# A change to a kernel

A Trainium2 kernel in raw Bass. Each change is traced through the code before it is run; then its result is given, and at the end why.

## The inputs

From the reference program:

~~~python
D_MODEL = 1024
BATCH = 1
SEQ = 512
DEPTH = 1
CTX_LEN = 256
GRID_W = 64
HEAD_DIM = 128
N_HEADS_GDN = 4
N_HEADS_RET = 4
W_GDN = N_HEADS_GDN * HEAD_DIM
W_RET = N_HEADS_RET * HEAD_DIM
MIX_WIDTH = W_GDN + W_RET
IN_COLS = 4 * W_GDN + 4 * N_HEADS_GDN + 4 * W_RET
CONV_K = 5
CHUNK = 64
D_FF = ((8 * D_MODEL + 3 * 256 - 1) // (3 * 256)) * 256
ROPE_THETA = 10000.0
ROPE_SEQ_PAIRS = 16
ROPE_ROW_PAIRS = 24
ROPE_COL_PAIRS = 24
HALF = HEAD_DIM // 2
NORM_EPS = 1e-6
DEPTH_2 = 2
D_CONV = D_MODEL
CONV_GROUPS = 8
SHORT_CONV_K = 3
D_RNN = D_MODEL
RNN_HEADS = 4
RNN_HEAD_DIM = D_RNN // RNN_HEADS
RNN_CONV_K = 4
LRU_C = 8.0
N_BRANCH = 2
D_FF_2 = 2816
D_IN = 3 * D_CONV + 2 * D_RNN + N_BRANCH * D_MODEL
SPLITS = (D_CONV, 2 * D_CONV, 3 * D_CONV, 3 * D_CONV + D_RNN, 3 * D_CONV + 2 * D_RNN)
ALPHA = (2.0 * DEPTH_2) ** 0.25
BETA = (8.0 * DEPTH_2) ** -0.25
LN_EPS = 1e-5
_drawn_inputs = setup_inputs
def setup_inputs(seed=0):
    out = dict(first_inputs(seed))
    for name, value in second_inputs(seed + 1).items():
        if name != "x":
            out[name + "_2"] = value
    return out
def setup_inputs(seed=0):
    import zlib
    import numpy as np
    out = dict(_drawn_inputs(seed))
    spreads = {}
    factors = {'gdn_norm_g': 3.252,
     'ret_norm_g': 2.932,
     'b_merge_2': 4.31,
     'rc_b_2': 3.503,
     'rg_b_2': 6.706}
    for name, (base, spread) in spreads.items():
        noise = np.random.default_rng([zlib.crc32(name.encode()), seed]).standard_normal(out[name].shape)
        drawn = base * np.exp(spread * noise) if base else spread * noise
        out[name] = jnp.asarray(drawn.astype(out[name].dtype))
    for name, factor in factors.items():
        out[name] = (out[name] * factor).astype(out[name].dtype)
    return out
~~~

## The kernel

This version passes the check below. Parts that the changes do not touch are left out, as marked.

~~~python
from contextlib import ExitStack, contextmanager
import numpy as np
import concourse.bass as bass
from concourse import mybir
F32 = mybir.dt.float32
F32R = mybir.dt.float32r
U8 = mybir.dt.uint8
ALU = mybir.AluOpType
ACT = mybir.ActivationFunctionType
P = 128
D = 1024
KT = D // P
CTX, LAT = 256, 512
TOK = CTX + LAT
H = 4
NC = TOK // P
NCC = CTX // P
FF = 2816
FT = FF // P
LAYERS = 2
# ... lines 21 to 23 left out
ALPHA = (2.0 * LAYERS) ** 0.25
LRU_C = 8.0
HSCALE = float(P) ** -0.5
TILES = 8
SLOTS, RAW = 4, 4
FIRST, BEHIND_SLOTS = 5, 3
N_PROJ = 7 * H + 1 + H
PARTS = 6
N_ADA = PARTS * KT
N_HEAD = N_PROJ
N_B1 = N_HEAD + KT + 2 * FT + FT
N_LAYER = 2 * 3 * FT + 3 * KT + 5 * H + 4 * KT + KT
N_CHUNKS = N_B1 + LAYERS * N_LAYER
N_STREAM = N_CHUNKS + SLOTS
# ... lines 38 to 52 left out
C_W = C_LAY + LAYERS * L_W
LAYER_STEPS = 156
SCRATCH = 1024
FAST_FROM, FAST_UNITS = 4, 18
FAST_CHUNKS = 2 * FAST_UNITS
PRODUCTS = 7
N_DONE = N_LAYER + 2 * FAST_UNITS * (PRODUCTS - 2)
N_HIGH = N_DONE + 2 * 3
# ... lines 61 to 66 stand in the diff
ITEMS += [("ab", 0)]
BEHIND = (2, 1, 1, 1, 2, 1, 0)
N_BEHIND = [BEHIND[i % 7] if i // 7 + 2 < PARTS else 0 for i in range(len(ITEMS))]
TURNS = {i: i // 7 + 2 for i in range(len(ITEMS)) if i % 7 == 6 and i // 7 + 2 < PARTS}
assert sum(N_BEHIND) == (PARTS - 2) * KT
DOWN = (4, 5, 6, 7, 0, 1, 3, 2)
MIXED = (0, 1, 3, 4, 5, 7, 6, 2)
FIRST_OUT = (4, 5, 6, 7, 0, 3, 1, 2)
SLICES = KT // 2
SQUARED = (0, 1, 4, 5, 2, 3, 6, 7)
HALF = LAT // 2
HALVES = (slice(0, HALF), slice(HALF, LAT))
class Norm:
    def __init__(self, order, last, moments, rows, second=None):
        self.order, self.last, self.lead = order, last, KT - last
# ... lines 82 to 86 left out
AFTER_DOWN = Norm(DOWN, 1, (6, 7), ((4, 2), (4, 5)), second=3)
AFTER_MERGE = Norm(MIXED, 3, (3, 6), ((4, 7), (4, 5)))
AFTER_FIRST = Norm(FIRST_OUT, 3, (6, 7), ((4, 3), (4, 5)))
STAT = (4, 5)
# ... lines 91 to 93 left out
LAYER_NORMS = (AFTER_DOWN, AFTER_MERGE, AFTER_DOWN)
UNITS = sum(n.units for n in LAYER_NORMS)
ADDS = sum(n.adds for n in LAYER_NORMS)
N_SP = NC * 8 + 8 + LAYERS * KT
class Tally:
    def __init__(self, start=0):
        self.base, self.k = start, 0
    def up(self, n=1):
        self.k += n
        return self.base + self.k
    @property
    def now(self):
        return self.base + self.k
@contextmanager
def rounds(engine, count, *pers):
    starts = [(t.base, t.k) for t, _ in pers]
# ... lines 110 to 117 left out
def layers(*pers):
    for i in range(LAYERS):
        for t, _ in pers:
            t.base, t.k = t.now, 0
        yield i
        for t, n in pers:
            assert i == LAYERS - 1 or t.k == n, (t.k, n)
def f32(ap):
    return ap.bitcast(F32)
def build(nc, x_in, stream, ada, params, consts, masks, rope, out):
    ctx = ExitStack()
    with ctx:
        base = 1152
        KB = 1024
# ... lines 132 to 136 left out
        acts = at("acts", 0, [P, 34, 2, LAT], F32R)
# ... lines 138 to 163 left out
        XO = 136 * KB
        X = at("X", XO, [P, KT, LAT])
# ... lines 166 to 172 left out
        plain_x = at("plain_x", 88 * KB, [P, KT, LAT])
# ... lines 174 to 234 left out
        s_first = [sem(f"first{i}") for i in range(FIRST)]
# ... lines 236 to 250 left out
        s_done = sem("done")
# ... lines 252 to 270 left out
        s_hh = sem("hh")
# ... lines 272 to 295 left out
        s_pre = sem("pre")
        s_pread = sem("pread")
        s_prm = sem("prm")
        s_prod = sem("prod")
# ... lines 300 to 320 left out
        s_silu = sem("silu")
# ... lines 322 to 324 left out
        s_sadd = sem("sadd")
# ... lines 326 to 341 left out
        s_xhi = sem("xhi")
        s_xl = [sem(f"xl{i}") for i in range(2)]
        s_xlo = sem("xlo")
        s_nrow = sem("nrow")
        s_xw = sem("xw")
# ... lines 347 to 381 left out
        sum_one, sum_two, sum_four = four(ps[4]), four(ps[5]), four(ps[6])
# ... lines 383 to 389 left out
        def _(sp):
# ... lines 391 to 412 left out
            split = Tally()
            part_n = 2 * KT
            for n in range(2, N_PROJ + 1):
# ... lines 416 to 425 left out
                if 2 <= n < 2 + len(ITEMS):
                    for _ in range(N_BEHIND[n - 2]):
# ... lines 428 to 431 left out
            for n in range(N_PROJ + 1, N_PROJ + 1 + -(N_PROJ + 1) % RAW):
                sp.wait_ge(s_lo, split.up())
                load_chunk(n, n % RAW)
            first = -(-(N_PROJ + 1) // RAW)
            count = N_STREAM // RAW - first
            with rounds(sp, count, (split, RAW)) as i:
                for s in range(RAW):
                    sp.wait_ge(s_lo, split.up())
                    load_chunk((i + first) * RAW + s, s)
            for n in range((first + count) * RAW, N_STREAM):
                sp.wait_ge(s_lo, split.up())
                load_chunk(n, n % RAW)
            for h, tokens in enumerate(HALVES):
                for k in range(KT):
                    sp.wait_ge(s_xw, 2 * KT * (3 * LAYERS + 1) + KT * h + k + 1)
                    sp.dma_start(out[:, k, tokens], X[:, k, tokens]).then_inc(s_res, 16)
            sp.wait_ge(s_res, 16 * (2 * KT + 1))
        @block.gpsimd
        def _(pool):
            hi = Tally()
            def low_part(slot):
                pool.wait_ge(s_hi, hi.up())
                for part in (slice(0, TILES // 2), slice(TILES // 2, TILES)):
                    last = nc.gpsimd.tensor_tensor(w_lo[:, slot, part, :], raw[:, slot % RAW, part, :],
                                                   f32(w_hi[:, slot, part, :]), ALU.subtract)
                last.then_inc(s_lo, 1)
# ... lines 458 to 464 left out
            with rounds(pool, N_PROJ // SLOTS, (hi, SLOTS)):
                for slot in range(SLOTS):
                    low_part(slot)
            for slot in range(SLOTS - 1 + N_PROJ % SLOTS):
                low_part(slot % SLOTS)
# ... lines 470 to 473 left out
            low_part((N_PROJ + SLOTS - 1) % SLOTS)
# ... lines 475 to 489 left out
            def low_parts(first, last):
                with rounds(pool, (last - first) // SLOTS, (hi, SLOTS)):
                    for j in range(SLOTS):
                        low_part((first + j) % SLOTS)
                for n in range(last - (last - first) % SLOTS, last):
                    low_part(n % SLOTS)
            sums, flo = Tally(), Tally()
            def third_of(gate, up):
                pool.wait_ge(s_raw[gate], loads[gate].now + 16)
                pool.wait_ge(s_raw[up], loads[up].now + 16)
                nc.gpsimd.tensor_tensor(third_sum[:, :, :], raw[:, up, low_half, :], raw[:, gate, low_half, :],
                                        ALU.subtract).then_inc(s_third_sum, 1)
                loads[gate].up(16)
                loads[up].up(16)
            def low_of(at, i, src):
                slot, tiles = half_slot(at, i)
                pool.wait_ge(s_hi, hi.now + i + 1)
                return nc.gpsimd.tensor_tensor(w_lo[:, slot, tiles, :], src, f32(w_hi[:, slot, tiles, :]), ALU.subtract)
            def operands(at, j, entry=None):
# ... lines 509 to 513 left out
                low_of(at, 0, raw[:, up, low_half, :]).then_inc(s_flo, 1)
                low_of(at, 2, third_sum[:, :, :]).then_inc(s_flo, 1)
                low_of(at, 4, raw[:, up, high_half, :]).then_inc(s_flo, 1)
                if entry is not None:
                    pool.wait_ge(s_cs, COPY_AT[entry] + 1)
                    for part in pieces:
                        nc.gpsimd.tensor_tensor(form_four[:, part, 1, :], fourth_sum[:, part, :],
                                                f32(form_four[:, part, 0, :]), ALU.subtract)
# ... lines 522 to 528 stand in the diff
                sums.up(4)
                loads = loads_before(at)
                operands(at, 0, ffn)
                n = at + FAST_CHUNKS
                with rounds(pool, FAST_UNITS // 2 - 1, (hi, 2 * PRODUCTS), (sums, 6), (flo, 6),
                            *((t, 16) for t in loads)):
                    for j in range(2):
                        operands(at, 1 - j)
                operands(at, 1)
# ... lines 538 to 544 stand in the diff
            slot = [0]
            n_hi, n_lo = Tally(), Tally()
            def chunk(outs):
                s = slot[0] % SLOTS
                slot[0] += 1
                pe.wait_ge(s_hi, n_hi.up())
                for k in range(TILES):
                    for o, xh, xl, start, stop in outs(k):
# ... lines 553 to 597 left out
            for j, k in enumerate(SQUARED[::2]):
# ... lines 599 to 609 left out
            def first_items():
                slots = [(slot[0] + i) % SLOTS for i in range(2)]
                slot[0] += 2
                for k in range(TILES):
                    pe.wait_ge(s_h1, k + 1)
                    for i, s in enumerate(slots):
# ... lines 616 to 623 left out
                    for i, s in enumerate(slots):
# ... lines 625 to 634 left out
                    elif k == 2:
# ... lines 636 to 638 left out
            for i, (kind, h) in enumerate(items + [(None, 0)] * 2):
                if kind:
                    if i >= 2:
                        pe.wait_ge(s_pread, i - 1)
                    L, C = ps[2 * (i % 2)], ps[2 * (i % 2) + 1]
# ... lines 644 to 652 left out
                    elif i > 1:
# ... lines 654 to 657 left out
                    for _ in range(N_BEHIND[i]):
# ... lines 659 to 759 left out
            def decay_rows(s):
                for d in range(2):
# ... lines 762 to 766 left out
                    row = NC * d + order[d][s]
# ... lines 768 to 864 left out
            def ret_sums(first):
                if first:
                    pe.wait_ge(s_hm, first)
                for h in (first, first + 1):
                    mm(ps[4 * (h % 2) + 2][:, :], ones[:, :], oret[:, h, :], start=True, stop=True).then_inc(s_hsum, 1)
            def ret_squares(first):
                pe.wait_ge(s_hrsq, first + 2)
# ... lines 872 to 982 left out
            def opening(banks, high, low, n, first=0, second=None):
# ... lines 984 to 990 left out
                for k in range(KT - 2):
                    pe.wait_ge(high, n.up())
# ... lines 993 to 1001 left out
                    pe.wait_ge(low, n.now)
# ... lines 1003 to 1017 left out
                for j in range(SLOTS):
                    for k in (KT - 2, KT - 1):
                        if j == 0:
                            pe.wait_ge(high, n.up())
                        high_high(j, k)
                        low_high(j, k)
                        if j == 0:
                            pe.wait_ge(low, n.now)
                        last = high_low(j, k)
                    last.then_inc(s_done, 1)
            def sums_so_far(norm, h, mean):
                tokens, bank = HALVES[h], ps[STAT[h]]
# ... lines 1030 to 1035 left out
            def sums_of_last(norm, h, mean):
                tokens, bank = HALVES[h], ps[STAT[h]]
# ... lines 1038 to 1048 left out
            def in_halves(norm, product, mean=True):
# ... lines 1050 to 1055 left out
                for i in range(norm.last):
                    pe.wait_ge(s_pre, before + (i + 1 if norm.second is None else 0))
                    product(1, i, None if i else first_sums).then_inc(s_done, 1)
            def opening_in_halves(norm, mean=True):
# ... lines 1060 to 1065 left out
                for h in range(2):
                    for k in range(KT):
                        pe.wait_ge(s_xhi, n_x.up())
                        for j in range(2):
                            if h == 0 and k == 0:
                                if j:
                                    pe.wait_ge(s_pre, n_pre.now + (norm.last - 1))
# ... lines 1073 to 1078 left out
                        pe.wait_ge(s_xlo, n_x.now)
# ... lines 1080 to 1101 left out
            def fast_unit(at, j):
                low = lambda k, x: acts[:, k, x, HALVES[0]]
# ... lines 1104 to 1106 left out
                first, second = (ps[2 * j][:, t] for t in HALVES)
# ... lines 1108 to 1110 left out
                for i in range(PRODUCTS):
                    s, tiles = half_slot(at, i)
# ... lines 1113 to 1136 left out
            def ffn(norm, fast_at, mean=True):
# ... lines 1138 to 1175 left out
                def down_one(q, n=TILES):
                    s = slot[0] % SLOTS
                    tiles = [(DOWN[4 + f // FT], f % FT) for f in range(TILES * q, TILES * q + n)]
# ... lines 1179 to 1199 left out
                def product(h, _, between=None):
                    out = ps[AFTER_DOWN.bank(KT - 1, h)][:, HALVES[h]]
                    for k in range(FT):
# ... lines 1203 to 1206 left out
                        hh, hl = acts[:, 8 + k, 0, HALVES[h]], acts[:, 8 + k, 1, HALVES[h]]
# ... lines 1208 to 1226 left out
            for l in layers(*tallies):
# ... lines 1228 to 1245 left out
                for h in range(H):
                    for j in range(2):
                        if h:
                            pe.wait_ge(s_xcf, n_mix["row"].up())
# ... lines 1250 to 1277 left out
                pe.wait_ge(s_xcf, n_mix["row"].now)
# ... lines 1279 to 1296 left out
        def _(act):
# ... lines 1298 to 1309 left out
            def done():
# ... lines 1311 to 1345 left out
            for i in range(n + 2):
                if i < n:
                    kind, h = items[i]
                    L, C = ps[2 * (i % 2)], ps[2 * (i % 2) + 1]
# ... lines 1350 to 1372 left out
                    elif kind in ROPED:
                        c, half = cbuf(i), (slice(0, P // 2), slice(P // 2, P))
                        parts = [(slice(0, CTX), C[:, 0:CTX]), (slice(CTX, TOK), L)] if kind == "rk" else [(slice(0, LAT), L)]
# ... lines 1376 to 1521 left out
            def head_operand(j):
                act.wait_ge(s_yf, j + 1)
                A(acts[:, j, 0, :], (oret if j < H else ogdn)[:, j % H, :], ACT.Copy).then_inc(s_mh, 1)
            for s in range(NC):
                both = [(d, order[d][s], 4 * d, gts[s % 2][d]) for d in range(2)]
                for lev in range(1, 7):
# ... lines 1528 to 1546 left out
                    if s < NC - 1:
                        k = ROWS_AT[s]
                        first = 1 if s >= NCC else 4
# ... lines 1550 to 1567 left out
            act.dma_start(X[:, :, :], x_in[:, :, CTX:TOK]).then_inc(s_res, 16)
# ... lines 1569 to 1578 left out
            pre, nrow, var, prod = (Tally() for _ in range(4))
            qadd, stat = Tally(KT // 2), Tally(1)
            def norm(n, b=None, mean=True, keep=False, ahead=(1,) * 5, result=False):
                A(epsc[:, 7:8], epsc[:, 0:1], ACT.Sqrt)
                first_add = qadd.now
                def square(i, tokens, adds):
                    act.wait_ge(s_pre, pre.up())
                    if adds:
                        act.wait_ge(s_qadd, first_add + adds)
                    A(tmp[i % 2][:, tokens], X[:, n.order[i], tokens], ACT.Square).then_inc(s_sqx, 1)
# ... lines 1589 to 1598 left out
                def tile(h, k):
                    row = ps[n.rows[h][k % 2]][:, 0:HALF]
# ... lines 1601 to 1603 left out
                    if not result:
                        A(acts[:, k, 0, HALVES[h]], row, kind, **shift).then_inc(s_xhi, 1)
                    A((plain_x if keep else X)[:, k, HALVES[h]], row, kind, **shift).then_inc(s_xw, 1)
# ... lines 1607 to 1639 left out
            def silu(j):
                A(tmp[0][:, :], ps[2 * j][:, :], ACT.Silu).then_inc(s_silu, 1)
            def hidden_high(unit):
                act.wait_ge(s_prod, 2 + prod.up())
                A(acts[:, bass.ds(unit + 8, 1), 0, :], tmp[1][:, :], ACT.Copy).then_inc(s_hh, 1)
# ... lines 1645 to 1650 left out
            def operand(at, j, i):
# ... lines 1652 to 1662 left out
                s, tiles = half_slot(at, i)
                A(w_hi[:, s, tiles, :], src, ACT.Copy).then_inc(s_hi, 1)
            def fast_unit(unit, j, formed):
                act.wait_ge(s_done, used.now + 2)
                A(first_copy, ps[2 * j][:, HALVES[0]], ACT.Copy).then_inc(s_cs, 1)
# ... lines 1668 to 1671 left out
                A(tmp[0][:, HALVES[1]], tmp[0][:, HALVES[1]], ACT.Silu).then_inc(s_silu, 1)
# ... lines 1673 to 1676 left out
                A(tmp[0][:, HALVES[0]], tmp[0][:, HALVES[0]], ACT.Silu).then_inc(s_silu, 1)
# ... lines 1678 to 1707 left out
            def ffn(fast_at):
# ... lines 1709 to 1721 left out
            for l in layers(*tallies):
# ... lines 1723 to 1726 left out
                for f in range(KT):
# ... lines 1728 to 1733 left out
                    A(acts[:, 8 + f, 0, :], mt[3][:, 0:LAT], ACT.Copy).then_inc(s_yah, 1)
                def split_row(h, j):
                    act.wait_ge(s_xcf, xcf.up())
                    A(acts[:, xcp(h, j), 0, :], xcb(h, j), ACT.Copy).then_inc(s_xch, 1)
                def split_h(h):
                    for j in range(2):
                        act.wait_ge(s_hg, hg.up())
                        A(acts[:, 16 + 2 * h + j, 0, :], geb(h, j), ACT.Copy).then_inc(s_ybh, 1)
# ... lines 1742 to 1804 left out
                for m in range(KT):
                    done()
                    act.wait_ge(s_merge, merge.now + merged(m))
                    A(acts[:, 24 + m, 0, :], tmp[2 + m % 2][:, :], ACT.Copy).then_inc(s_mh, 1)
# ... lines 1809 to 1817 left out
        def _(dve):
            V = nc.vector
            TT, TS, STT, CP = V.tensor_tensor, V.tensor_scalar, V.scalar_tensor_tensor, V.tensor_copy
# ... lines 1821 to 1833 left out
            for j, k in enumerate(SQUARED[::2]):
                dve.wait_ge(s_sqx, 2 * j + 2)
                TT(sqs[:, k, :], sqs[:, k, :], sqs[:, k + 1, :], ALU.add).then_inc(s_qadd, 1)
# ... lines 1837 to 1841 left out
            def part_cols(part, bank):
                dve.wait_ge(s_acol, SLICES + part - 2 + 1)
                m = slice(KT * part, KT * (part + 1))
                TT(mod[:, m, :], ps[bank][:, 0:2 * KT].rearrange("p (m v) -> p m v", v=2),
                   prm[:, C_ADAB + KT * part:C_ADAB + KT * (part + 1)].unsqueeze(2).to_broadcast([P, KT, 2]),
                   ALU.add).then_inc(s_part, 1)
# ... lines 1848 to 1869 left out
            parts = ((1, slice(0, CTX)), (0, slice(CTX, TOK)))
# ... lines 1871 to 1889 left out
            for i in range(n + 2):
# ... lines 1891 to 1894 left out
                if i < n and items[i][0] in CONV + ROPED:
# ... lines 1896 to 1911 left out
                    else:
# ... lines 1913 to 1918 left out
                        TT(dst[:, h, :], dst[:, h, :], c[:, 0:m], ALU.add).then_inc(s_roped, 1)
# ... lines 1920 to 1946 left out
            STT(v[1], v[0], -1.0, v[0], ALU.mult, ALU.max).then_inc(s_spa, 1)
# ... lines 1948 to 1982 left out
            TT(tok[:, 7, :], ps[7][:, 192:240], tok[:, 3, :], ALU.subtract).then_inc(s_g, 1)
# ... lines 1984 to 2093 left out
            def ret_centred(first):
                dve.wait_ge(s_hm, H)
                dve.wait_ge(s_hrsq, H)
                for h in (first, first + 1):
                    TT(oret[:, h, :], oret[:, h, :], hn[h], ALU.add).then_inc(s_hm, 1)
            def ret_variances(first):
                for h in (first, first + 1):
                    dve.wait_ge(s_hss, h + 1)
                    dve.wait_ge(s_hm2, h + 1)
                    STT(tmp[h][:, :], ps[4 * (h % 2) + 2][:, :], 1.0 / P, hm2[h], ALU.mult,
                        ALU.subtract).then_inc(s_hvar, 1)
            def head_result(j):
# ... lines 2106 to 2112 left out
                STT(src, src, gn, gate, ALU.mult, ALU.mult).then_inc(s_yf, 1)
            def head_low(j):
                dve.wait_ge(s_yf, j + 1)
                dve.wait_ge(s_mh, j + 2)
                TT(acts[:, j, 1, :], (oret if j < H else ogdn)[:, j % H, :], f32(acts[:, j, 0, :]),
                   ALU.subtract).then_inc(s_mlo, 1)
# ... lines 2119 to 2148 left out
            for s in range(NC):
# ... lines 2150 to 2183 left out
                for d, c, b, t in both:
                    if s < NC - 1:
                        dve.wait_ge(s_kv[d], s + 1)
                        for h in range(H):
# ... lines 2188 to 2190 left out
                            else:
                                last = STT(t[11][:, h, :], t[11][:, h, :], tok[:, 6, col:col + 1],
                                           ps[b + 3][:, h * P:(h + 1) * P], ALU.mult, ALU.add)
# ... lines 2194 to 2197 left out
                        dve.wait_ge(s_god[d], s - NCC + 1)
                        add_rows(s, d, c, ogdn, ps[b + 2]).then_inc(s_go[d], 1)
            head_low(1)
            for j in range(2, H):
                head_result(j)
                head_low(j)
            for j in range(H, 2 * H + 1):
                if j < 2 * H:
# ... lines 2206 to 2212 stand in the diff
                square = sqx.now
                dve.wait_ge(s_dve, step.now)
                def plus_residual(i, h, tokens):
                    k = n.order[i]
                    residual(k, ps[n.bank(i, h)], tokens).then_inc(s_pre, 1)
                    pre.up()
                def add_row(i, tokens):
                    if i > 1:
                        dve.wait_ge(s_sadd, sadd.now)
                    dve.wait_ge(s_pre, pre.now)
                    TT(s[:, tokens], X[:, n.order[0], tokens] if i == 1 else s[:, tokens], X[:, n.order[i], tokens],
                       ALU.add).then_inc(s_sadd, 1)
                    sadd.up()
                def add_square(i, unit, tokens):
# ... lines 2227 to 2229 left out
                    TT(q[:, tokens], tmp[0][:, tokens] if i == 1 else q[:, tokens], tmp[i % 2][:, tokens],
                       ALU.add).then_inc(s_qadd, 1)
# ... lines 2232 to 2240 left out
                for i in range(n.lead, KT):
                    dve.wait_ge(s_out, out_t.up())
                    plus_residual(i, 0, HALVES[0])
                    if rows and i < KT - 1:
                        add_row(i, HALVES[0])
                    add_square(i - 1, i - 1, HALVES[0] if i > n.lead else slice(0, LAT))
                def second_unit(j):
                    i = n.lead + j
                    dve.wait_ge(s_done, done.up(FT // 2 if n.last == 1 else 1))
                    plus_residual(i, 1, HALVES[1])
                    if rows and i < KT - 1:
                        add_row(i, HALVES[1])
                def second_square(j):
                    add_square(n.lead + j, n.lead + n.last + j, HALVES[1])
                def half(h, between):
                    tokens, stats, moments = HALVES[h], ps[STAT[h]], ps[n.moments[h]]
                    negative, factor = moments[:, 0:HALF], moments[:, HALF:LAT]
                    row = lambda k: ps[n.rows[h][k % 2]][:, 0:HALF]
                    centred = [None] * KT
# ... lines 2260 to 2271 stand in the diff
                        link(TS(negative, stats[:, 0:HALF], -1.0 / D, None, ALU.mult))
                        link(TS(tmp[0][:, tokens], stats[:, 0:HALF], -1.0 / D, None, ALU.mult))
                        link(TT(tmp[0][:, tokens], negative, tmp[0][:, tokens], ALU.mult))
                        STT(stats[:, HALF:LAT], stats[:, HALF:LAT], 1.0 / D, tmp[0][:, tokens], ALU.mult,
                            ALU.subtract).then_inc(s_var, 1)
                        centre(0)
                        centre(1)
                    between(-1)
                    dve.wait_ge(s_std, std.up())
# ... lines 2281 to 2295 stand in the diff
                def between(k):
                    if n.last == 1:
                        if k == 3:
                            second_unit(0)
                    elif k == -1:
                        second_unit(0)
                    elif k == 1:
                        second_unit(1)
                        second_square(0)
                    elif k == 4:
                        second_unit(2)
                        second_square(1)
# ... lines 2308 to 2313 stand in the diff
                if i == 0:
                    dve.wait_ge(s_done, done.up(FT // 2))
                elif i > 3:
                    dve.wait_ge(s_out, out_t.up())
            def plain_unit(unit, j):
                dve.wait_ge(s_hid, hid.now)
                dve.wait_ge(s_silu, silu.up())
                dve.wait_ge(s_done, done.up(2))
                TT(tmp[1][:, :], tmp[0][:, :], ps[2 * j + 1][:, :], ALU.mult).then_inc(s_prod, 1)
                dve.wait_ge(s_prod, 2 + prod.up())
                dve.wait_ge(s_hh, hh.up())
                TT(acts[:, bass.ds(unit + 8, 1), 1, :], tmp[1][:, :],
                   f32(acts[:, bass.ds(unit + 8, 1), 0, :]), ALU.subtract).then_inc(s_hid, 1)
                hid.up()
            cs, comb, sums = Tally(), Tally(2), Tally()
            def bank_sum(banks, x, tiles, subtracted):
                for i, total in enumerate(in_banks(banks)):
                    part = slice(tiles + KT // 4 * i, tiles + KT // 4 * (i + 1))
                    last = TT(total, x[:, part, HALVES[1]], subtracted(i, total), ALU.subtract)
                last.then_inc(s_sums, 1)
                sums.up()
            def bank_low(form, banks, high):
                dve.wait_ge(s_hi, high)
                for part, total in zip(pieces, in_banks(banks)):
                    last = TT(form[:, part, 1, :], total, f32(form[:, part, 0, :]), ALU.subtract)
                last.then_inc(s_slo, 1)
            def fast_hidden(ffn, x):
                at, hi = FAST_AT[ffn], Tally(HIGH_AT[ffn])
                loads = loads_before(at)
                def weight_sum(j, n):
                    gate, up = (at + 2 * j) % RAW, (at + 2 * j + 1) % RAW
                    if n == 0:
                        dve.wait_ge(s_raw[gate], loads[gate].up(16))
                        ins = TT(sum_one, raw[:, gate, low_half, :], raw[:, gate, high_half, :], ALU.add)
                    elif n == 1:
                        dve.wait_ge(s_raw[up], loads[up].up(16))
                        dve.wait_ge(s_sums, sums.now)
                        ins = TT(sum_two, sum_one, raw[:, up, low_half, :], ALU.subtract)
                    else:
                        dve.wait_ge(s_sums, sums.now)
                        ins = TT(sum_four, raw[:, up, high_half, :], sum_two, ALU.subtract)
                    ins.then_inc(s_sums, 1)
                    sums.up()
                def low_of(i, src):
                    s, tiles = half_slot(at, i)
                    dve.wait_ge(s_hi, hi.now + i + 1)
                    TT(w_lo[:, s, tiles, :], src, f32(w_hi[:, s, tiles, :]), ALU.subtract).then_inc(s_slo, 1)
                def fast_unit(unit, j, formed):
                    first, second = (ps[2 * j][:, t] for t in HALVES)
# ... lines 2363 to 2380 stand in the diff
                    if formed:
                        low_of(3, sum_one)
                    dve.wait_ge(s_done, products + 6)
                    TT(gate_one, third_out, second_sum, ALU.add).then_inc(s_comb, 1)
                    dve.wait_ge(s_hid, hid.now)
                    dve.wait_ge(s_silu, silu.up(2))
                    TT(tmp[1][:, HALVES[0]], gate_one, first, ALU.mult)
                    dve.wait_ge(s_done, products + 7)
                    TT(fourth, fourth, second_sum, ALU.add).then_inc(s_comb, 1)
                    dve.wait_ge(s_comb, added + 5)
                    TT(tmp[1][:, HALVES[1]], gate_two, fourth, ALU.mult).then_inc(s_prod, 1)
                    if formed:
                        low_of(6, sum_four)
                        hi.up(PRODUCTS)
                    dve.wait_ge(s_prod, 2 + prod.up())
                    dve.wait_ge(s_hh, hh.up())
                    TT(acts[:, bass.ds(unit + 8, 1), 1, :], tmp[1][:, :],
                       f32(acts[:, bass.ds(unit + 8, 1), 0, :]), ALU.subtract).then_inc(s_hid, 1)
                    for t, n in ((done, PRODUCTS), (comb, 5), (hid, 1)):
                        t.up(n)
                half = KT // 2
                early = lambda i, _: x[:, KT // 4 * i:KT // 4 * (i + 1), HALVES[0]]
                late = lambda i, _: x[:, KT // 4 * i:KT // 4 * (i + 1), HALVES[1]]
# ... lines 2404 to 2412 left out
                for part, total in zip(pieces, in_banks(4)):
                    last = TT(fourth_sum[:, part, :], x[:, half + part.start:half + part.stop, HALVES[0]], total,
                              ALU.subtract)
# ... lines 2416 to 2418 left out
                dve.wait_ge(s_slo, ffn * 3 * (FAST_UNITS + 1) + 3)
                for n in range(3):
                    weight_sum(0, n)
                plain_unit(FAST_FROM - 2, 0)
                low_of(1, sum_two)
                low_of(3, sum_one)
                plain_unit(FAST_FROM - 1, 1)
                low_of(6, sum_four)
                hi.up(PRODUCTS)
                cs.up()
                with rounds(dve, FAST_UNITS // 2 - 1, (done, 2 * PRODUCTS), (hi, 2 * PRODUCTS), (cs, 2),
                            (silu, 4), (comb, 10), (sums, 6), (prod, 2), (hid, 2), (hh, 2),
# ... lines 2431 to 2435 left out
            def modulated(part):
                return lambda k, bank, t: STT(X[:, k, t], bank[:, t], mod[:, KT * part + k, 0:1], X[:, k, t],
                                              ALU.mult, ALU.add)
            done.up(N_HEAD)
            dve.wait_ge(s_res, 16)
            norm(AFTER_FIRST, modulated(2), chunk_ready, mean=False, rows=False,
                 g=lambda k: coef[:, 2, k:k + 1], b=lambda k: mod[:, 3 * KT + k, 0:1])
            fast_hidden(0, plain_x)
            norm(AFTER_DOWN, modulated(5), down_ready, mean=False, g=lambda k: prm[:, C_FING + k:C_FING + k + 1])
            yah, xch, ybh, sig, ath, root, mg, gelu = (Tally() for _ in range(8))
            yaf, xcf, m2, hg, merges = (Tally() for _ in range(5))
            ya, mlo, mh = Tally(1), Tally(1 + 2 * H), Tally(1 + 2 * H)
            tallies = [(done, N_DONE), (sqx, UNITS), (stat, 6), (std, 6), (xw, 48), (silu, 44 + 2 * FAST_UNITS), (hh, 44),
                       (comb, 10 * FAST_UNITS), (sums, 6 * FAST_UNITS + 8),
                       (out_t, 11), (prod, 44), (pre, UNITS), (qadd, ADDS), (sadd, ADDS), (cs, KT + 2 * FAST_UNITS + 2), (yah, KT),
                       (xch, KT), (ybh, KT), (sig, H), (ath, KT), (root, KT), (mg, 2 * KT), (mh, KT),
# ... lines 2452 to 2458 stand in the diff
                step.up()
            def ln(j):
                c = lambda base: (lambda k: lay[:, base + KT * j + k:base + KT * j + k + 1])
                return dict(g=c(L_LNG), b=c(L_LNB))
            half_of = lambda k, bank, t: STT(X[:, k, t], bank[:, t], 0.5, X[:, k, t], ALU.mult, ALU.add)
            all_of = lambda k, bank, t: TT(X[:, k, t], X[:, k, t], bank[:, t], ALU.add)
            for l in layers(*tallies):
                lay = prm[:, C_LAY + l * L_W:C_LAY + (l + 1) * L_W]
                fast_hidden(2 * l + 1, X)
                scaled_x()
                norm(AFTER_DOWN, half_of, down_ready, **ln(0))
# ... lines 2470 to 2472 left out
                for f in range(KT):
                    b = 3 * (f % 2)
                    dve.wait_ge(s_cs, cs.up())
                    dve.wait_ge(s_done, done.up(2))
# ... lines 2477 to 2479 left out
                    for a in (1, 2):
                        link(STT(y, mt[1][:, a:LAT + a], par(L_SC + KT * a + f), y, ALU.mult, ALU.add))
                    dve.wait_ge(s_done, done.up())
# ... lines 2483 to 2486 left out
                    TT(acts[:, 8 + f, 1, :], mt[3][:, 0:LAT], f32(acts[:, 8 + f, 0, :]), ALU.subtract).then_inc(s_ya, 1)
# ... lines 2488 to 2492 left out
                def merge_rnn(m, chunks):
                    g, b = gates[m % 3], tmp[2 + m % 2][:, :]
                    dve.wait_ge(s_mg, mg.base + 2 * m + 2)
                    dve.wait_ge(s_done, done.up(chunks))
                    link(TT(g[1], g[1], ps[rnn_bank(m)][:, :], ALU.mult))
                    dve.wait_ge(s_mlo, mlo.now)
                    TT(b, g[0], g[1], ALU.add).then_inc(s_merge, 1)
                    dve.wait_ge(s_merge, merges.now + merged(m))
                    dve.wait_ge(s_mh, mh.up())
                    TT(acts[:, 24 + m, 1, :], b, f32(acts[:, 24 + m, 0, :]), ALU.subtract).then_inc(s_mlo, 1)
                    mlo.up()
                def filter_row(h, j):
                    f, y = 2 * h + j, xcb(h, j)
                    dve.wait_ge(s_done, done.now + (5 * h + j if h else j + 1))
                    link(TS(y, ps[j][:, :], par(L_RC + 3 * KT + f), par(L_RCB + f), ALU.mult, ALU.add))
                    for s in (1, 2, 3):
                        last = STT(y[:, s:LAT], ps[j][:, 0:LAT - s], par(L_RC + KT * (3 - s) + f), y[:, s:LAT],
                                   ALU.mult, ALU.add)
# ... lines 2511 to 2515 left out
                    TT(acts[:, xcp(h, j), 1, :], y, f32(acts[:, xcp(h, j), 0, :]), ALU.subtract).then_inc(s_xc, 1)
                def gate_inputs(h):
# ... lines 2518 to 2522 left out
                    for j in range(2):
                        last = STT(ps[4 + j][:, :], mt[12 + j][:, 0:LAT], 1.0, ps[6 + j][:, :], ALU.add, ALU.mult)
                    last.then_inc(s_m2, 1)
                    m2.up()
                def scans(h):
# ... lines 2528 to 2534 left out
                    for j in range(2):
                        last = V.tensor_tensor_scan(ps[6 + j][:, :], mt[10 + j][:, 0:LAT], ps[4 + j][:, :], 0.0,
                                                    ALU.mult, ALU.add)
# ... lines 2538 to 2542 left out
                def low_h(h):
                    dve.wait_ge(s_hg, hg.now)
                    for j in range(2):
                        p = 16 + 2 * h + j
                        dve.wait_ge(s_ybh, ybh.up())
                        TT(acts[:, p, 1, :], geb(h, j), f32(acts[:, p, 0, :]), ALU.subtract).then_inc(s_yb, 1)
# ... lines 2549 to 2568 left out
                norm(AFTER_MERGE, all_of, chunk_ready, **ln(1))
                fast_hidden(2 * l + 2, X)
# ... lines 2571 to 2660 left out
def _constants():
# ... lines 2662 to 2664 left out
    row = np.broadcast_to(i[None, :] + 1.0, (P, P)).astype(np.float32)
# ... lines 2666 to 2669 left out
    for lev in range(7):
        s = 1 << lev
        same = i[:, None] // (2 * s) == i[None, :] // (2 * s)
        low = same & (i[:, None] // s % 2 == 1) & (i[None, :] // s % 2 == 0)
# ... lines 2674 to 2688 left out
def host_arrays(a):
# ... lines 2690 to 2692 left out
    first = ada[:2 * KT].reshape(2, 2, 4, P, 4, 2 * P).transpose(4, 0, 1, 3, 2, 5).reshape(2 * KT, P, D)
# ... lines 2694 to 2702 left out
def kernel(**inputs):
# ... lines 2704 to 2711 left out
    result = run_bass_kernel_spmd(nc, [arrays], core_ids=[0])
    out = np.asarray(result.results[0]["out"])
    return np.ascontiguousarray(out.transpose(2, 1, 0).reshape(1, LAT, D))
~~~

## The check

Each version is built for the chip and then run in the instruction-level simulator with its race detector on. The run must end, and the outputs must be finite and agree with the reference within bounds. A version can fail by a data race, a semaphore race, a deadlock, NaN or inf, wrong values, a read of memory that it has not written, or a refusal by the build. The simulator fills memory that was never written with NaN and refuses most reads of bytes that still belong to an earlier tile. The race detector takes semaphore waits and drains, with what follows from them, as order. Queue order serves between TensorE's matmuls and transposes, except in the row-tile case below; on another engine it does not order a compute instruction's write after an earlier compute instruction's read, whatever the distance. It also counts as data races, when nothing orders them, two engines on one PSUM bank and 32-partition quadrant, reads included; two matmuls from different row tiles of one tiling mode into one bank and quadrant; and two Pool instructions in which different Q7 cores both read or both write the same 16 partitions, the cores being counted from each operand's start partition. A wait on an engine's compute instruction covers its earlier compute instructions. Most reads of SBUF or PSUM bytes last written under another tensor's name are refused, padding included.

## Change 1, to the kernel above

~~~diff
--- before.py
+++ after.py
@@ -61,6 +61,7 @@
 FFN_AT = [N_HEAD + KT] + [N_B1 + l * N_LAYER + n for l in range(LAYERS) for n in (0, N_LAYER - 3 * FT)]
 FAST_AT = [n + 2 * FAST_FROM for n in FFN_AT]
 HIGH_AT = [n + f * (FAST_UNITS * (PRODUCTS - 2) + 3) for f, n in enumerate(FAST_AT)]
+NEXT_AT = [FFN_AT[0]] + [n for l in range(LAYERS) for n in (FFN_AT[2 * l + 1], FFN_AT[2 * l + 1] + 3 * FT, FFN_AT[2 * l + 2])]
 COPY_AT = [f * (FAST_UNITS + 1) + f // 2 * KT for f in range(len(FAST_AT))]
 assert FAST_FROM % 2 == 0 and FAST_FROM + FAST_UNITS == FT and RAW == SLOTS
 ITEMS = [(kind, h) for pair in (("k", "rk"), ("v", "rq"), ("q", "z"), ("rg",)) for h in range(H) for kind in pair]
@@ -522,7 +523,23 @@
                 pool.wait_ge(s_sums, sums.up(3))
                 low_of(at, 5, raw[:, gate, high_half, :]).then_inc(s_lo, 2)
                 hi.up(PRODUCTS)
-            n = N_PROJ + SLOTS
+            xw, normed = Tally(), [0]
+            def tile_low(x, h, tiles):
+                for k in tiles:
+                    pool.wait_ge(s_xw, xw.up())
+                    nc.gpsimd.tensor_tensor(acts[:, k, 1, HALVES[h]], x[:, k, HALVES[h]],
+                                            f32(acts[:, k, 0, HALVES[h]]), ALU.subtract).then_inc(s_xlo, 1)
+            def norm_low(norm, x, first):
+                after = NEXT_AT[normed[0]]
+                normed[0] += 1
+                low_parts(first, after + 1)
+                parts = (range(4), range(4, KT), ()) if norm.last == 1 else (range(2), range(2, 5), range(5, KT))
+                for i, tiles in enumerate(parts):
+                    low_part((after + 1 + i) % SLOTS)
+                    tile_low(x, 0, tiles)
+                tile_low(x, 1, range(KT))
+                return after + SLOTS
+            n = norm_low(AFTER_FIRST, plain_x, N_PROJ + SLOTS)
             for ffn, at in enumerate(FAST_AT):
                 low_parts(n, at)
                 hi.up(3)
@@ -538,7 +555,12 @@
                 for m in range(n, n + SLOTS):
                     low_part(m % SLOTS)
                 n += SLOTS
-            low_parts(n, N_STREAM)
+                if ffn == 2 * LAYERS:
+                    low_parts(n, N_STREAM)
+                else:
+                    n = norm_low(AFTER_DOWN, X, n)
+                    if ffn % 2:
+                        n = norm_low(AFTER_MERGE, X, n)
         @block.tensor
         def _(pe):
             mm = nc.tensor.matmul
@@ -2206,7 +2228,8 @@
                     head_result(j)
                 if j > H:
                     head_low(j - 1)
-            done, silu, hh, out_t, prod, pre, sadd, xhi, xw, xlo = (Tally() for _ in range(10))
+            done, silu, hh, out_t, prod, pre, sadd, xw = (Tally() for _ in range(8))
+            xlo = Tally(2 * 2 * KT)
             hid, stat, std, sqx, qadd = Tally(1), Tally(1), Tally(1), Tally(KT), Tally(KT // 2)
             def norm(n, residual, ready, mean=True, rows=True, g=None, b=None, result=False):
                 q, s = tmp[2], tmp[3]
@@ -2260,12 +2283,6 @@
                     def centre(k):
                         TT(X[:, k, tokens], X[:, k, tokens], negative, ALU.add).then_inc(s_dve, 1)
                         centred[k] = step.up()
-                    def low(k):
-                        dve.wait_ge(s_xw, xw.up())
-                        low_part, high = acts[:, k, 1, tokens], f32(acts[:, k, 0, tokens])
-                        (STT(low_part, row(k), b(k), high, ALU.add, ALU.subtract) if b else
-                         TT(low_part, row(k), high, ALU.subtract)).then_inc(s_xlo, 1)
-                        xlo.up()
                     dve.wait_ge(s_stat, stat.up())
                     dve.wait_ge(s_pre, pre.now)
                     if mean:
@@ -2281,15 +2298,11 @@
                     link(V.reciprocal(factor, stats[:, HALF:LAT]))
                     for k in range(KT + 1):
                         if k < KT:
-                            if not result and (h or k > 1):
-                                dve.wait_ge(s_xlo, xlo.now)
-                            elif result and KT * h + k > 1:
+                            if KT * h + k > 1:
                                 dve.wait_ge(s_xw, xw.now + (KT * h + k - 1))
                             if mean:
                                 dve.wait_ge(s_dve, centred[k])
                             STT(row(k), X[:, k, tokens], g(k), factor, ALU.mult, ALU.mult).then_inc(s_nrow, 1)
-                        if k and not result:
-                            low(k - 1)
                         if mean and k + 2 < KT:
                             centre(k + 2)
                         between(k)
@@ -2308,6 +2321,7 @@
                 half(0, between)
                 half(1, lambda k: None)
                 sqx.up(n.units)
+                xw.up(2 * KT)
             def chunk_ready(_):
                 dve.wait_ge(s_done, done.up())
             def down_ready(i):
@@ -2363,18 +2377,18 @@
                     third_out, fourth = ps[7][:, HALVES[j]], ps[2 * j + 1][:, 0:HALF]
                     gate_one, gate_two = (tmp[0][:, t] for t in HALVES)
                     products, added = done.now, comb.now
-                    if formed:
-                        weight_sum(1 - j, 0)
-                        weight_sum(1 - j, 1)
                     dve.wait_ge(s_done, products + 2)
                     dve.wait_ge(s_cs, cs.up())
                     TT(second_sum, second, first_copy, ALU.add).then_inc(s_comb, 1)
                     if formed:
-                        weight_sum(1 - j, 2)
-                        low_of(1, sum_two)
+                        weight_sum(1 - j, 0)
+                        weight_sum(1 - j, 1)
                     dve.wait_ge(s_done, products + 3)
                     dve.wait_ge(s_comb, added + 1)
                     TT(third, third_out, second_sum, ALU.add).then_inc(s_comb, 1)
+                    if formed:
+                        weight_sum(1 - j, 2)
+                        low_of(1, sum_two)
                     dve.wait_ge(s_done, products + 4)
                     dve.wait_ge(s_comb, added + 2)
                     TT(gate_two, fourth, third, ALU.add).then_inc(s_comb, 1)
@@ -2452,7 +2466,7 @@
                        (gelu, KT), (yaf, KT), (xcf, KT), (m2, H), (hg, KT), (merges, 2 * KT), (ya, KT), (mlo, KT), (hid, 44),
                        (xlo, 48), (step, LAYER_STEPS)]
             def scaled_x():
-                dve.wait_ge(s_xlo, xlo.now)
+                dve.wait_ge(s_xlo, xlo.up(2 * KT))
                 for k in range(KT):
                     last = TS(X[:, k, :], X[:, k, :], ALPHA, None, ALU.mult)
                 last.then_inc(s_dve, 1)
~~~

### Trace

1. The hunks in order.
 - `NEXT_AT`: a list of chunk indices, host side only.
 - Pool, first hunk: `tile_low` and `norm_low`. They write `acts[:, k, 1, half]`, read X or `plain_x`, wait on `s_xw`, increment `s_xlo`, and renumber the Pool's chunk calls.
 - Pool, second hunk: calls `norm_low` after each FFN except the last.
 - DVE tallies: `xhi` goes, `xw = Tally()`, and `xlo = Tally(2 * 2 * KT)`.
 - DVE `norm`: `low` and its calls go; the row wait becomes `s_xw`; `xw.up(2 * KT)` comes at the end.
 - `fast_unit`: `weight_sum` calls move later among the combinations (`s_sums`, `s_comb`).
 - `scaled_x`: the wait becomes `xlo.up(2 * KT)`.

2. `NEXT_AT` values. N_PROJ = 7*4+1+4 = 33 and KT = 8, so FFN_AT[0] = 41; FT = 22, so N_B1 = 33+8+66 = 107 = FFN_AT[1]. The list is [41, 107, 173, FFN_AT[2], FFN_AT[3], FFN_AT[3]+66, FFN_AT[4]], seven entries. The calls of `norm_low` are one before the loop, then ffn 0: one, 1: two, 2: one, 3: two, 4: none, which makes seven. The indices close.

3. Chunk counts on the Pool. The first call has first = 37 and after = 41: `low_parts(37, 42)` takes 37 to 41, the three `low_part` calls take 42, 43 and 44, and the return value is 45 = after + SLOTS. Then `low_parts(45, 49)` meets FAST_AT[0] = 49. After ffn 0, n = 49+36+4 = 89 and `norm_low` runs 89 to 107, then three more, and returns 111. No chunk is skipped or taken twice. Whether the ACT makes highs 42 to 44 early enough rests on lines of its `norm` that are left out.

4. Operands and order of `tile_low`. It reads X or `plain_x` (tensors in SBUF, not PSUM) and `acts` high, and writes `acts` low. The Trainium skill's PSUM page forbids PSUM to GpSimd; the old subtraction read the PSUM row, the new one does not. The ACT writes `acts[:, k, 0, ...]` with `s_xhi` and then X with `s_xw`; a wait on the second covers the first. The per-tile order of `s_xw` is h, then k, matching the Pool's loops. AFTER_FIRST reads `plain_x`, which is the `keep` destination. Value: X holds row + shift in fp32, so the difference is the same low part as before. This closes.

5. Rows in PSUM. `wait_ge(s_xw, xw.now + (KT*h + k - 1))`: for h = 0, k = 2 it asks for 1, so the ACT is done with row 0 in bank 4 before row 2 is written there. For h = 1, k = 0 it asks for 7, so tile 6 of the first half (bank 4) is read. For h = 1, k = 1 it asks for 8; for k = 7, 14, which covers row 5 in bank 5. Each rewritten bank has its previous ACT reader done. In the gap between halves, the ACT may still read row 7 of half 0 (bank 2, 3 or 7 by norm), while the DVE opens half 1 on bank 5 and moments bank 7, 7 or 6: AFTER_DOWN has 2 against 7, AFTER_FIRST 3 against 7, AFTER_MERGE 7 against 6. No clash.

6. The end of `norm`. The last DVE wait on `s_xw` now covers 14 of 16 tiles, where the removed `low(7)` waited for all 16. `fast_hidden` next uses `x[:, ..., HALVES[1]]` and sums in banks 4 up, where rows 6 and 7 of half 1 lay. Is a wait between them? The lines that open it (2404 to 2412) are left out, so a race there is possible but not shown.

7. `s_xlo` against the DVE tally. The old `xlo = Tally()` started at 0, and `low` gave one increment and one `xlo.up()` per tile. Before the layers there are two norms, AFTER_FIRST and AFTER_DOWN, 16 tiles each, so the first `scaled_x` waited for 32, exactly the count produced. Now `low` is gone, and no printed line between the definition and `layers` advances `xlo`: it starts at 2*2*8 = 32 and stays there.

8. First trip of the layer loop. `layers` sets base = 32, k = 0. The order is `fast_hidden(1, X)`, `scaled_x()`, `norm(AFTER_DOWN, half_of, ...)`. `scaled_x` has `dve.wait_ge(s_xlo, xlo.up(2 * KT))`. `Tally.up` adds first: `self.k += n`, then `return self.base + self.k`. The wait is for 32 + 16 = 48.

9. Can `s_xlo` reach 48 by then? The Pool has run `norm_low` for AFTER_FIRST (16) and for AFTER_DOWN after ffn 0 (32 in all). Increment 33 comes from the third `norm_low`, whose `tile_low` waits `s_xw` ≥ 33. The ACT gives that only in the third norm, from a row that the DVE writes with `s_nrow` in `norm(AFTER_DOWN, half_of, ...)`, which stands behind the blocked wait in the DVE's queue.

10. Could another producer supply 16 more? In the old code the DVE waited on `s_xlo` at its own tally from 0 to prove its own low parts had landed, and SP's `2 * KT * (3 * LAYERS + 1)` for `s_xw` agrees with a start from 0. Extra increments would have kept the old waits from proving that the latest low parts had landed. So the count stands at 32, and DVE waits for Pool, Pool for ACT, ACT for DVE. The start value would suit a wait on the current value; with `up` it is one norm too high.

11. Is the total consistent with a layer? `(xlo, 48)` is three calls of 16 per layer, which satisfies the `layers` assertion if `scaled_x` is called three times (lines partly left out). The builder's Python count is thus content; the surplus of 16 persists at every call.

12. `fast_unit` hunk. `weight_sum(1-j, 0)`, then 1, then 2 keep their relative order, so `sums.up()` values and the six per pair are unchanged; `sum_two` is still formed before `low_of(1, sum_two)`. The ACT's copy of the sums simply waits longer. Where the ACT places that copy against its Silu work is partly left out; nothing printed closes a cycle.

13. Weighing. The wait for 48 in the first `scaled_x` is certain on every schedule: its missing 16 increments depend on the norm after it. The possible race at the start of `fast_hidden` (step 6) would come earlier, in ffn 0, but hangs on lines left out. Should those lines instead wait on `xlo.now`, that value is already 32 against 16 in ffn 0, and the hang only comes sooner. The forecast is a deadlock.

Verdict before the run: it deadlocks (chance of passing: 4 in 100).

### Result

The version deadlocked.

~~~text
DeadlockException: Deadlock detected!
simulate(): machine quiescent with 52 timeline(s) still parked — deadlock:
  core 0 I-18245: parked on SemWait { wait: SyncWait { sync_type: semaphore, id: 182, ant_name: Some("pre"), wait_mode: sem_ge_imm, wait_value: Some(21), wait_reg: None }, receive_overhead_ns: 8 }
  core 0 I-22519: parked on SemWait { wait: SyncWait { sync_type: semaphore, id: 242, ant_name: Some("xlo"), wait_mode: sem_ge_imm, wait_value: Some(48), wait_reg: None }, receive_overhead_ns: 7 }
  core 0 I-25160: parked on SemWait { wait: SyncWait { sync_type: semaphore, id: 173, ant_name: Some("lo"), wait_mode: sem_ge_reg, wait_value: None, wait_reg: Some("SP_tmp_349") }, receive_overhead_ns: 0 }
[cut]
~~~

## Trying a fix

Steps 8 and 9 found it: `xlo` at 48 is the first `scaled_x`, 32 + 16, against 32 increments. `pre` at 21 likely is the ACT awaiting the third norm behind it. `lo` is register-held and the list cut. The start must be one norm lower.

~~~diff
--- before.py
+++ after.py
@@ -2230,5 +2230,5 @@
                     head_low(j - 1)
             done, silu, hh, out_t, prod, pre, sadd, xw = (Tally() for _ in range(8))
-            xlo = Tally(2 * 2 * KT)
+            xlo = Tally(2 * KT)
             hid, stat, std, sqx, qadd = Tally(1), Tally(1), Tally(1), Tally(KT), Tally(KT // 2)
             def norm(n, residual, ready, mean=True, rows=True, g=None, b=None, result=False):
~~~

With the start at 16, the first `scaled_x` waits for 32, the count of two finished norms. Three calls a layer, which `(xlo, 48)` demands, then wait for 48 and 64, then 80, 96 and 112; the Pool's seven `norm_low` calls give exactly 112. Each wait still covers the Pool's last read of X. The open risk is step 6: `norm` waits for 14 of its 16 `s_xw`, and left-out lines must order the sums after it. Chance of passing: 82 in 100.

The patched version passed the check.

The pass confirms that a start of 16 ends the deadlock; the patched version was not run on a chip. The patch cures the fault, adds no order beyond the scaling of X after the Pool's reads, and gives up no part of the change. That left-out lines order the sums after the norm was a guess in the forecast; the pass shows only that no race was reported. No hunk was tested alone.

## Why change 1 failed

The rule is in the code: `Tally.up` returns the increased count, so start plus n must count every increment that the wait has to cover, and must not exceed the increments that can be made without passing the wait itself. Before the change `low` made each increment in the DVE's own queue and counted it with `xlo.up()`, so `xlo.now` could not run ahead. A chip would be harmed too: the Trainium skill's page on debugging hangs lists unsatisfiable semaphore waits as a cause of kernel hangs (not run).

The trace in hindsight. Steps 7 to 9 decided it, and they hold: a start of 32, a first wait for 48, and 32 increments available.

Steps 3, 6 and 12 rested partly on left-out lines. The doubt of step 6, the last DVE wait covering 14 of 16 tiles, concerns lines that the patched version also has, and that version passed the race detector. Step 13's side case, a sooner hang in ffn 0 on `xlo.now`, did not arise: the wait that hung was the one for 48.

To carry over. When a change replaces a wait on a tally's current value by one on `up(n)`, as can happen when the increments move to another engine, recompute the tally's start. Start plus n must not exceed the increments that can be made without passing that wait, or it deadlocks, and must not fall short of those that the wait has to cover, or it orders too little.
